# A change to a kernel

A Trainium2 kernel in raw Bass. Each change is traced through the code before it is run; then its result is given, and at the end why.

## The inputs

From the reference program:

~~~python
D_MODEL = 1024
BATCH = 1
SEQ = 256
DEPTH = 2
CHUNK = 64
N_MIXERS = 2
GLA_HEADS = 4
GLA_DK = D_MODEL // 2
GLA_DV = D_MODEL
GLA_DK_HEAD = GLA_DK // GLA_HEADS
GLA_DV_HEAD = GLA_DV // GLA_HEADS
GLA_GATE_RANK = 16
GLA_GATE_TAU = 16.0
GLA_IN_WIDTH = 2 * GLA_DK + 2 * GLA_DV + GLA_GATE_RANK
ATT_HEADS = 16
ATT_HEAD_DIM = D_MODEL // ATT_HEADS
LEFT_CHUNKS = 8
BAND = (LEFT_CHUNKS + 1) * CHUNK
MAX_REL = 128
N_REL = 2 * MAX_REL + 1
D_FF = 4 * D_MODEL
DEEPNORM_ALPHA = (2.0 * DEPTH) ** 0.25
DEEPNORM_BETA = (8.0 * DEPTH) ** -0.25
LN_EPS = 1e-5
RMS_EPS = 1e-6
NEG_INF = -1e30
N_GLA_LAYERS = (DEPTH + 1) // 2
N_ATT_LAYERS = DEPTH // 2
DEPTH_2 = 1
POOL_WIDTH = D_MODEL // 2
POOL_GROUPS = 4
POOL_GROUP_DIM = POOL_WIDTH // POOL_GROUPS
POOL_WINDOWS = (2, 4, 8, 16)
N_HEADS = 8
HEAD_DIM = 64
ATTN_WIDTH = N_HEADS * HEAD_DIM
ROT_DIM = HEAD_DIM // 4
ROPE_THETA = 500000.0
IDX_HEADS = 8
IDX_DIM = 64
TOPK_MAX = 256
Q_BLOCK = 128
N_BRANCH = 2
D_FF_2 = 2816
def setup_inputs(seed=0):
    out = dict(first_inputs(seed))
    for name, value in second_inputs(seed + 1).items():
        if name != "x":
            out[name + "_2"] = value
    return out
def setup_inputs(seed=0):
    import zlib
    import numpy as np
    out = dict(_drawn_inputs(seed))
    spreads = {}
    factors = {'gla_b_gk': 4.377,
     'gla_g_norm': 6.865,
     'att_b_in': 4.776,
     'att_rel_bias': 4.151,
     'conv_b_2': 4.264}
    for name, (base, spread) in spreads.items():
        noise = np.random.default_rng([zlib.crc32(name.encode()), seed]).standard_normal(out[name].shape)
        drawn = base * np.exp(spread * noise) if base else spread * noise
        out[name] = __import__('jax').numpy.asarray(drawn.astype(out[name].dtype))
    for name, factor in factors.items():
        out[name] = (out[name] * factor).astype(out[name].dtype)
    return out
~~~

## The kernel

This version passes the check below. Parts that the changes do not touch are left out, as marked.

~~~python
from contextlib import ExitStack
import numpy as np
import concourse.bass as bass
from concourse import mybir
F32 = mybir.dt.float32
F32R = mybir.dt.float32r
I32 = mybir.dt.int32
ACT = mybir.ActivationFunctionType
ALU = mybir.AluOpType
AX = mybir.AxisListType
P = 128
D = 1024
# ... lines 13 to 34 left out
CW = 2048
N_RAW, N_SPLIT, N_ADA_RING = 3, 3, 3
ADA_COLS = 6 * D
ADA_CHUNKS = KT * ADA_COLS // CW
HALF = 512
# ... lines 40 to 55 left out
J_MIX, J_MERGE, J_OUT2, J_CONV = 97, 116, 120, 124
# ... lines 57 to 64 left out
W = {name: i for i, name in enumerate(USES)}
# ... lines 66 to 79 left out
HELD = (J_MLP0 + 1, J_ATT + 1, J_MLP1 + 1, J_MIX + 1, J_CONV + 1)
# ... lines 81 to 87 left out
def build(nc, weights, ada, vecs, x_in, x_rows, ln_rows, final_row, w_gk2, rel_bias, pool_w, rope, pool_count, out):
    with ExitStack() as ctx:
# ... lines 90 to 99 left out
        weight_hi = [sb(f"weight_hi{i}", [P, CW], F32R) for i in range(N_SPLIT)]
        weight_lo = []
# ... lines 102 to 112 left out
        act_hi = sb("act_hi", [P, KT, S], F32R)
        act_lo = sb("act_lo", [P, KT, S], F32R)
# ... lines 115 to 118 left out
        ident = sb("ident", [P, P])
# ... lines 120 to 124 left out
        ones_sq = sb("ones_sq", [P, P])
# ... lines 126 to 155 left out
        def bank(w):
            return work[w % 2]
# ... lines 158 to 219 left out
        N_BIAS = 4
# ... lines 221 to 268 left out
        MLPS = ((D_FF // 256, 2, J_MLP0, "up0_", 0), (D_FF // 256, 2, J_MLP1, "up1_", 16), (FT2, 1, J_CONV, "cv", 32))
# ... lines 270 to 285 left out
        bias_full = [sem(f"bias_full{i}") for i in range(N_BIAS)]
        tables_in = [sem(f"tables_in{i}") for i in range(3)]
        hi_full = [sem(f"hi_full{i}") for i in range(N_SPLIT)]
        lo_full = [sem(f"lo_full{i}") for i in range(N_SPLIT)]
        chunk_done = sem("chunk_done")
# ... lines 291 to 295 left out
        c_exp, c_done, c_summed, c_row_in, y_bank, normed, act_normed, shift_in, x_turned, v_done, ss_in, var_in, row_pow, full_in = (
            sem(n) for n in ("c_exp", "c_done", "c_summed", "c_row_in", "y_bank", "normed", "act_normed", "shift_in", "x_turned", "v_done", "ss_in", "var_in", "row_pow", "full_in"))
# ... lines 298 to 321 left out
        def emptied(w):
            return bank_free[w % 2], w // 2
# ... lines 324 to 333 left out
        def x_ready(at, t=0):
            return lambda k: (lo_in, LO_AT[at] + KT * t + k + 1)
# ... lines 336 to 339 left out
        def sync_program(e):
# ... lines 341 to 343 left out
            for j, size in enumerate(SIZES):
                if j < N_RAW:
                    e.wait_ge(ada_used, (1, 3, 5)[j])
                else:
                    e.wait_ge(lo_full[j % N_SPLIT], (j - N_RAW) // N_SPLIT + 1)
# ... lines 349 to 356 left out
        def tensor_program(e):
            def mm(o, a, b, start=False):
                return e.matmul(o, a, b, start=start, stop=False, skip_group_check=True)
# ... lines 360 to 371 left out
            def chunk(j, outs, m_hi, m_lo, nk=KT, wide=256, ready=None):
                at = products(j, outs, m_hi, m_lo, nk, wide, True, False)
                e.wait_ge(hi_full[j % N_SPLIT], j // N_SPLIT + 1)
                for n in range(len(outs)):
                    for k in range(nk):
                        o, one, two, _, start = at(n, k)
                        if ready and n == 0:
                            e.wait_ge(*ready(k))
                        mm(o, *one, start=start)
                        mm(o, *two)
                e.wait_ge(lo_full[j % N_SPLIT], j // N_SPLIT + 1)
                for n in range(len(outs)):
                    for k in range(nk):
                        o, _, _, three, _ = at(n, k)
                        last = mm(o, *three)
                last.then_inc(chunk_done, 1)
            def chunk_by_k(j, w, ready):
                e.wait_ge(*emptied(w))
                at = products(j, work_tiles(w), act_hi, act_lo, KT, 256, True, False)
                e.wait_ge(hi_full[j % N_SPLIT], j // N_SPLIT + 1)
                for k in range(KT):
                    e.wait_ge(*ready(k))
                    for n in range(2):
                        o, one, two, _, start = at(n, k)
                        mm(o, *one, start=start)
                        mm(o, *two)
                e.wait_ge(lo_full[j % N_SPLIT], j // N_SPLIT + 1)
# ... lines 399 to 401 left out
                last.then_inc(chunk_done, 1)
            def rows_of(j, at, t, n, m_hi, m_lo, k0, nk, fresh, lo):
                w = (weight_lo if lo else weight_hi)[j % N_SPLIT][:, 0:nk * D].rearrange("p (k n) -> p k n", k=nk)
                ts, c = slice(t * P, (t + 1) * P), slice(n * HALF, (n + 1) * HALF)
# ... lines 406 to 413 left out
            def row_half(j, at, t, m_hi, m_lo, k0, nk, fresh):
                e.wait_ge(hi_full[j % N_SPLIT], j // N_SPLIT + 1)
                for n in range(2):
                    rows_of(j, at, t, n, m_hi, m_lo, k0, nk, fresh, False)
                e.wait_ge(lo_full[j % N_SPLIT], j // N_SPLIT + 1)
# ... lines 419 to 421 left out
            def row_chunk(j, at, m_hi, m_lo, k0, nk, fresh):
                e.wait_ge(hi_full[j % N_SPLIT], j // N_SPLIT + 1)
# ... lines 424 to 426 left out
                e.wait_ge(lo_full[j % N_SPLIT], j // N_SPLIT + 1)
# ... lines 428 to 430 left out
                last.then_inc(chunk_done, 1)
            def tail(at, inputs, nk, between=None):
# ... lines 433 to 436 left out
                if between:
                    between()
                e.wait_ge(*two)
                e.wait_ge(hi_full[j2 % N_SPLIT], j2 // N_SPLIT + 1)
                for n in range(2):
                    rows_of(j2, at, 0, n, b_hi, b_lo, b0, nk, False, False)
                    if n == 0:
                        e.wait_ge(lo_full[j2 % N_SPLIT], j2 // N_SPLIT + 1)
                    rows_of(j2, at, 0, n, b_hi, b_lo, b0, nk, False, True).then_inc(y_bank, 1)
                for n in range(2):
                    rows_of(j1, at, 1, n, a_hi, a_lo, a0, nk, False, False)
                    last = rows_of(j1, at, 1, n, a_hi, a_lo, a0, nk, False, True)
                    if n:
                        last.then_inc(chunk_done, 1)
                    rows_of(j2, at, 1, n, b_hi, b_lo, b0, nk, False, False)
                    rows_of(j2, at, 1, n, b_hi, b_lo, b0, nk, False, True).then_inc(chunk_done if n else y_bank, 1)
            def last_tail(inputs):
# ... lines 454 to 460 left out
                e.wait_ge(hi_full[j2 % N_SPLIT], j2 // N_SPLIT + 1)
                for n in range(2):
                    rows_of(j2, 5, 0, n, b_hi, b_lo, 0, 1, False, False)
                    if n == 0:
                        e.wait_ge(lo_full[j2 % N_SPLIT], j2 // N_SPLIT + 1)
                    rows_of(j2, 5, 0, n, b_hi, b_lo, 0, 1, False, True).then_inc(y_bank, 1)
                rows_of(j1, 5, 1, 1, a_hi, a_lo, 0, 1, False, False)
                rows_of(j1, 5, 1, 1, a_hi, a_lo, 0, 1, False, True).then_inc(chunk_done, 1)
                for n in range(2):
                    rows_of(j2, 5, 1, n, b_hi, b_lo, 0, 1, False, False)
                    rows_of(j2, 5, 1, n, b_hi, b_lo, 0, 1, False, True).then_inc(chunk_done if n else y_bank, 1)
            def turn(at, t):
                for n in range(2):
                    e.wait_ge(*rows_normed(at, t, n))
                    for k in range(4 * n, 4 * n + 4):
# ... lines 476 to 509 stand in the diff
                return [(y_acc[:, first + i, :], 2 + (first + i) // 2) for i in range(n)]
            def project(j, w):
                e.wait_ge(*emptied(w))
                chunk(j, work_tiles(w), act_hi, act_lo)
            def first_mods(f):
                slot = f % N_ADA_RING
                raw = ada_raw[slot][:, :].rearrange("p (k n) -> p k n", k=KT)
                e.wait_ge(ada_full[slot], 16 * (f // N_ADA_RING + 1))
                if f >= 2:
                    e.wait_ge(u_mods, f - 1)
                for x in range(2):
                    c = slice(x * P, (x + 1) * P)
                    for k in range(U_ROWS, KT):
                        mm(ps[:, 6 + f % 2, c], raw[:, k, c], c_act[:, k:k + 1].broadcast_to([P, P]),
                           start=(x == 0 and k == U_ROWS))
                e.wait_ge(ada_used, f + 1)
                for x in range(2):
                    last = mm(ps[:, 6 + f % 2, x * P:(x + 1) * P], ada_acc[:, (2 * f + x) * P:(2 * f + x + 1) * P], ones_sq[:, :])
                last.then_inc(u_summed, 1)
            def first_chunk(j, outs, wide, tiles):
                at = products(j, outs, act_hi, act_lo, KT, wide, True, False)
                e.wait_ge(hi_full[j], 1)
                e.wait_ge(lo_full[j], 1)
                for k in tiles:
                    e.wait_ge(lo_in, LO_U + k + 1)
                    for n in range(len(outs)):
                        o, one, two, three, start = at(n, k)
                        mm(o, *one, start=start)
                        mm(o, *two)
                        last = mm(o, *three)
                return last
            e.wait_ge(consts_in, 5)
            for _ in range(U_BUSY):
                e.matmul(ps[:, 5, 0:P], ones_sq[:, :], ident[:, :], start=True, stop=True, skip_group_check=True)
# ... lines 544 to 555 left out
            for j, outs, wide, _ in first:
                first_chunk(j, outs, wide, (KT - 1,)).then_inc(chunk_done, 1)
# ... lines 558 to 560 left out
            for h in range(GLA_H):
                last = e.matmul(gate_ps[:, h, :], g_w2[:, h * P:(h + 1) * P], g_gk[0:GLA_RANK, :], start=True, stop=True,
                                skip_group_check=True)
# ... lines 564 to 566 left out
            def gla_scores(h):
# ... lines 568 to 571 left out
                for t in range(ST):
                    c = slice(t * P, (t + 1) * P)
                    e.matmul(a_ps[:, t, :], g_kn[:, h, c], g_q[:, h, c], start=True, stop=True, skip_group_check=True)
                    e.matmul(a_ps[:, 2 + t, :], g_kp[:, h, c], g_qn[:, h, c], start=True, stop=True,
                             skip_group_check=True)
# ... lines 577 to 583 left out
            def gla_states(h):
# ... lines 585 to 590 left out
                for c in (0, 2, 1):
                    p0 = CHUNK * (c % 2)
                    last = e.matmul(u_ps[:, U_AT[c], :], ket_of[h][p0:p0 + CHUNK, c // 2, :],
                                    g_v[p0:p0 + CHUNK, c // 2, h * GLA_DV:(h + 1) * GLA_DV], start=True, stop=True,
                                    skip_group_check=True)
# ... lines 596 to 644 left out
            e.wait_ge(*emptied(W["o0"]))
            e.wait_ge(*emptied(W["o1"]))
# ... lines 647 to 651 left out
            out0_half(0, 1).then_inc(chunk_done, 1)
# ... lines 653 to 657 left out
            out0_half(1, 1).then_inc(chunk_done, 1)
# ... lines 659 to 661 left out
            turn(0, 0)
            keep_busy("up0_0", 10)
            turn(0, 1)
            keep_busy("up0_0", 5)
            def up_down(m, at):
                n_blocks, tiles, _, _, h0 = MLPS[m]
# ... lines 668 to 671 left out
                chunk_by_k(up_chunk(m, 0), up_use(m, 0), x_ready(at))
                project(up_chunk(m, 1), up_use(m, 1))
                for i in range(2, n_blocks - 1):
                    down(i - 2)
                    project(up_chunk(m, i), up_use(m, i))
                project(up_chunk(m, n_blocks - 1), up_use(m, n_blocks - 1))
                down(n_blocks - 3)
                if m == 2:
                    last_tail([((hid_lo_in, h0 + i + 1), hid_hi[m][i % 2], hid_lo[m][i % 2])
                               for i in (n_blocks - 2, n_blocks - 1)])
                else:
# ... lines 683 to 689 stand in the diff
                sp = ps[:, 2 + h % 2, 0:3 * P]
                if h >= 2:
                    e.wait_ge(biased, 2 * (n - 1))
                e.matmul(sp[:, 0:P], qs[rows, k, 0:P], ks[rows, k, 0:P], start=True, stop=True, skip_group_check=True)
                e.matmul(sp[:, P:3 * P], qs[rows, k, P:S], ks[rows, k, :], start=True, stop=True,
                         skip_group_check=True).then_inc(s_done, 1)
            def att_turn(n, h, s_sb, ready):
# ... lines 697 to 699 left out
                e.wait_ge(*ready)
                for a in range(3):
                    last = e.matmul(pp[:, a, :], s_sb[h % 2][:, a * P:(a + 1) * P], ident[:, :], is_transpose=True,
                                    start=True, stop=True, skip_group_check=True)
                last.then_inc(turned, 1)
            def values2(h):
                n, vs, pt_sb = ATT_H + h, m_v, m_pt
                e.wait_ge(*evacuated(W["mv1"]))
# ... lines 708 to 714 left out
                e.matmul(o[:, 0:P], vs[:, 0, vh], pt[:, 0, :], start=True, stop=False, skip_group_check=True)
                e.matmul(o[:, P:S], vs[:, 0, vh], pt[:, 1, :], start=False, stop=False, skip_group_check=True)
                e.matmul(o[:, P:S], vs[:, 1, vh], pt[:, 2, :], start=False, stop=True,
                         skip_group_check=True).then_inc(pv_done, 1)
# ... lines 719 to 724 left out
            def values1(p):
# ... lines 726 to 730 left out
                for i in range(2):
# ... lines 732 to 735 left out
                    last = e.matmul(o[:, i, 1, :], pt[:, 2, :], at_v[:, 1, vh], start=False, stop=True,
                                    skip_group_check=True)
# ... lines 738 to 748 left out
            for slot in range(ATT_PAIRS):
                heads = (2 * slot, 2 * slot + 1)
                for h in heads:
                    scores1(h)
                if slot < 6:
                    project(J_ATT + 4 + slot, W[f"qk{slot + 2}"])
                else:
                    v_half(J_ATT + 10, slot - 6, W[f"av{slot - 4}"])
                if 0 <= slot - 2 < 4:
                    turn_out(slot - 2)
                if 0 <= slot - 1 < 4:
                    values1(slot - 1)
# ... lines 761 to 767 left out
            e.wait_ge(*emptied(W["y0"]))
            e.wait_ge(*emptied(W["y1"]))
# ... lines 770 to 776 left out
            out1_half(0, 1).then_inc(chunk_done, 1)
            turn_out(6)
            turn_out(7)
            out1_half(1, 1).then_inc(chunk_done, 1)
            e.wait_ge(pt_in, ATT_H)
            tail(2, [((lo_in, LO_ATT + 2 * i + 2), at_hi, at_lo, 2 * i) for i in (2, 3)], 2)
            turn(2, 0)
            keep_busy("up1_0", 8)
            turn(2, 1)
            keep_busy("up1_0", 4)
# ... lines 787 to 794 stand in the diff
                    e.wait_ge(roped, 3 * n)
                e.matmul(ps[:, 7, 0:x.shape[1] * S].rearrange("p (a t) -> p a t", a=x.shape[1]), rot_t, x, start=True,
                         stop=True, skip_group_check=True).then_inc(rope_done, 1)
            def index_scores(h):
# ... lines 799 to 804 left out
                e.matmul(sp[:, 0:P], m_iq[rows, n, 0:P], m_ik[rows, 0:P], start=True, stop=True, skip_group_check=True)
                e.matmul(sp[:, P:3 * P], m_iq[rows, n, P:S], m_ik[rows, :], start=True, stop=True,
                         skip_group_check=True).then_inc(idx_done, 1)
            jx = J_MIX + 2
            wh, wl = (x[jx % N_SPLIT][:, 0:KT * INDEX_W].rearrange("p (k n) -> p k n", k=KT)
                      for x in (weight_hi, weight_lo))
            e.wait_ge(*emptied(W["idx"]))
            e.wait_ge(hi_full[jx % N_SPLIT], jx // N_SPLIT + 1)
            e.wait_ge(lo_full[jx % N_SPLIT], jx // N_SPLIT + 1)
            for k in range(KT):
                for o, c in ((bank(W["idx"])[:, 0:S], slice(0, P)), (bank(W["idx"])[0:IDX_H, S:2 * S], slice(P, INDEX_W))):
                    mm(o, wh[:, k, c], act_hi[:, k, :], start=(k == 0 and c.start == 0))
                    mm(o, wh[:, k, c], act_lo[:, k, :])
                    last = mm(o, wl[:, k, c], act_hi[:, k, :])
            last.then_inc(chunk_done, 1)
            project(J_MIX + 3, W["iq0"])
            e.wait_ge(*evacuated(W["idx"]))
            for t in range(ST):
                last = e.matmul(iw_ps[:, t, :], m_iw_rows[0:IDX_H, t * P:(t + 1) * P], ident[0:IDX_H, 0:IDX_H],
                                is_transpose=True, start=True, stop=True, skip_group_check=True)
# ... lines 825 to 844 left out
            def pool_half(half):
                w = W[f"pool{half}"]
                e.wait_ge(*emptied(w))
                e.wait_ge(pooled, 2 * half + 2)
                for i in range(2):
                    g = 2 * half + i
                    last = e.matmul(bank(w)[:, i * S:(i + 1) * S], m_pw[:, g, :], m_up[:, g, :], start=True, stop=True,
                                    skip_group_check=True)
# ... lines 853 to 872 left out
            for h in range(2):
# ... lines 874 to 877 left out
                chunk(J_MERGE + 2 * h, y_tiles(0, 4), m_mix_hi, m_mix_lo, nk=4, wide=512,
                      ready=(lambda k: (mix_lo_in, k + 1)) if h == 0 else None)
# ... lines 880 to 883 left out
                chunk(J_MERGE + 2 * h + 1, y_tiles(4, 4), m_o_hi, m_o_lo, nk=4, wide=512,
                      ready=(lambda k: (att_out, k + 1)) if h == 0 else None)
# ... lines 886 to 896 left out
        def scalar_program(e):
            own = Steps(act_step)
            def split_hi(j):
                r, h, size = j % N_RAW, j % N_SPLIT, SIZES[j]
                e.wait_ge(raw_full[r], 16 * (j // N_RAW + 1))
                if j >= N_SPLIT:
                    e.wait_ge(chunk_done, j - N_SPLIT + 1)
                e.activation(weight_hi[h][:, 0:size], weight_raw[r][:, 0:size], ACT.Copy).then_inc(hi_full[h], 1)
            def evacuate(j, w, dst, src, scale=1.0):
                e.wait_ge(chunk_done, j + 1)
# ... lines 907 to 911 left out
            def input_hi(at):
                for k in range(KT):
# ... lines 914 to 916 left out
                    if k % 4 < 2:
                        e.activation(act_hi[:, k, :], turned_pair(at, k), func, bias=bias, scale=scale).then_inc(hi_in, 1)
                        e.activation(square[:, k, :], turned_pair(at, k), func, bias=bias, scale=scale).then_inc(hi_in, 1)
                    else:
                        e.wait_ge(full_in, FULL_AT[at] + k // 4 * 2 + k % 4 - 1)
                        e.activation(act_hi[:, k, :], square[:, k, :], ACT.Copy).then_inc(hi_in, 1)
            def input_hi_half(at, t):
                ts = slice(t * P, (t + 1) * P)
                e.wait_ge(x_turned, 4 * at + 2 * t + 1)
                for k in range(4):
                    src = turned_tile(at, t, k)
                    scale, bias, func = modulation(at, k)
                    e.activation(act_hi[:, k, ts], src, func, bias=bias, scale=scale).then_inc(hi_in, 1)
# ... lines 930 to 932 left out
                for k in range(4, KT):
                    e.wait_ge(full_in, FULL_AT[at] + 4 * t + k - 3)
                    e.activation(act_hi[:, k, ts], full[:, k, :], ACT.Copy).then_inc(hi_in, 1)
            def norm_rows(at, t, n):
                z = dev_rows[:, t, n * HALF:(n + 1) * HALF]
                e.wait_ge(shift_in, SHIFT_AT[at] + t + 1)
                e.activation(z, z, ACT.Identity, bias=row_root[:, t, 2:3],
                             scale=row_root[:, t, 1:2]).then_inc(act_normed, 1)
# ... lines 941 to 949 left out
            for k in range(KT):
                scale, bias = norm_scale[:, 0, k:k + 1], mod(0, 0, k)
                e.wait_ge(u_mods, k + 1)
                e.activation(act_hi[:, k, :], dev[:, k, :], ACT.Identity, bias=bias, scale=scale).then_inc(hi_in, 1)
# ... lines 954 to 959 left out
            e.wait_ge(chunk_done, 3)
# ... lines 961 to 1000 left out
            def v_out(j, w, dst, t):
                e.wait_ge(*((chunk_done, j + 2) if t else (v_done, V_PAIRS.index(j) + 1)))
                e.activation(dst, bank(w), ACT.Copy).then_inc(bank_free[w % 2], 1)
            def sigmoid_half(j, n):
                e.wait_ge(*((chunk_done, j + 2) if n % 2 else (v_done, V_PAIRS.index(j) + 1)))
# ... lines 1006 to 1049 left out
            for n in range(2):
                norm_rows(0, 0, n)
            split_hi(HELD[0])
            norm_rows(0, 1, 1)
            input_hi(0)
            def mlp(m):
                n_blocks = MLPS[m][0]
                h0 = MLPS[m][4]
                def hidden(i):
                    e.wait_ge(*evacuated(up_use(m, i)))
                    if i >= 2:
                        e.wait_ge(chunk_done, down_chunk(m, i - 2) + 1)
# ... lines 1062 to 1067 left out
                for i in range(2, n_blocks - 1):
# ... lines 1069 to 1071 left out
                last = down_chunk(m, n_blocks - 1)
                split_hi(last)
                hidden(n_blocks - 1)
                split_hi(last + 1)
            mlp(0)
# ... lines 1077 to 1084 stand in the diff
                j = J_ATT + 2 + n
                dst, first = (at_q, at_k)[n % 2], n // 2 * 2 + (n % 2) * KT
                e.wait_ge(chunk_done, j + 1)
# ... lines 1088 to 1119 left out
            for slot in range(ATT_PAIRS):
                heads = (2 * slot, 2 * slot + 1)
# ... lines 1122 to 1161 left out
            e.wait_ge(chunk_done, J_MIX + 3)
            e.activation(m_ik[:, :], bank(W["idx"])[:, 0:S], ACT.Copy).then_inc(ik_in, 1)
# ... lines 1164 to 1216 left out
            for h in range(2):
                split_hi(J_MERGE + 2 * h + 2)
                split_hi(J_MERGE + 2 * h + 3)
                for i in range(2):
                    c = slice(4 * h + 2 * i, 4 * h + 2 * i + 2)
                    e.wait_ge(merge_sum, 2 * h + i + 1)
                    e.wait_ge(chunk_done, J_MERGE)
                    e.activation(act_hi[:, c, :], dev[:, c, :], ACT.Copy).then_inc(merge_cast, 1)
# ... lines 1225 to 1235 left out
            def conv(i, mid=None):
                w, p = W[f"cv{i}"], i % 2
                e.wait_ge(chunk_done, up_chunk(2, i) + 1)
# ... lines 1239 to 1249 left out
                if i >= 2:
                    e.wait_ge(chunk_done, down_chunk(2, i - 2) + 1)
# ... lines 1252 to 1268 left out
        def vector_program(e):
            own = Steps(dve_step)
            def split_lo(j, part=0, parts=1):
                r, h, n = j % N_RAW, j % N_SPLIT, SIZES[j] // parts
                a, b = part * n, (part + 1) * n
                e.wait_ge(hi_full[h], j // N_SPLIT + 1)
                if j in MOVED and part == parts - 1:
                    c, a = slice(a, b - HALF), b - HALF
                    if c.start < c.stop:
                        e.tensor_tensor(weight_lo[h][:, c], weight_raw[r][:, c], weight_hi[h][:, c].bitcast(F32),
                                        ALU.subtract)
                c, at = slice(a, b), ASIDE if j in MOVED and part == parts - 1 else 0
                ins = e.tensor_tensor(weight_lo[h][:, a + at:b + at], weight_raw[r][:, c], weight_hi[h][:, c].bitcast(F32),
                                      ALU.subtract)
                if part == parts - 1:
                    ins.then_inc(lo_full[h], 1)
            ada_at = [0]
            def ada_chunk():
                n = ada_at[0]
                ada_at[0] += 1
                (layer, which), q, slot = MODS[(n - KT) // 4], (n - KT) % 4, n % N_ADA_RING
                e.wait_ge(ada_full[slot], 16 * (n // N_ADA_RING + 1))
                e.wait_ge(c_row_in, 1)
                for x in range(2):
                    raw, col = ada_raw[slot][:, x * D:(x + 1) * D], KT * which + 2 * q + x
                    ins = e.scalar_tensor_tensor(out=raw, in0=raw, scalar=1.0, in1=c_row[:, :], op0=ALU.mult, op1=ALU.mult,
                                                 accum_out=mods[layer][:, col:col + 1])
                ins.then_inc(ada_used, 1)
            def add_bias(layer, which, kinds=1):
                w, b = kinds * KT, VEC["b_ada"] + 48 * layer + KT * which
                m = mods[layer][:, KT * which:KT * which + w]
                e.wait_ge(ada_used, mods_end(layer, which + kinds - 1))
                e.tensor_tensor(m, m, vec[:, b:b + w], ALU.add).then_inc(mods_in, 1)
            def gate_columns(at):
                layer, which = GATE_MODS[at]
                b = VEC["b_ada"] + 48 * layer + KT * which
                m = mods[layer][:, KT * which:KT * which + KT]
                e.wait_ge(ada_used, mods_end(layer, which))
                e.scalar_tensor_tensor(out=m, in0=m, scalar=1.0, in1=vec[:, b:b + KT], op0=ALU.add,
                                       op1=ALU.add).then_inc(gates_in, 1)
            def first_input():
# ... lines 1310 to 1321 left out
                for f in range(KT):
                    slot = f % N_ADA_RING
# ... lines 1324 to 1327 left out
                    e.wait_ge(ada_full[slot], 16 * (f // N_ADA_RING + 1))
# ... lines 1329 to 1348 left out
            def input_lo(at, between=None):
                def residue(k):
# ... lines 1351 to 1355 left out
                    e.tensor_tensor(act_lo[:, k, :], square[:, k, :], act_hi[:, k, :].bitcast(F32),
# ... lines 1357 to 1359 left out
                for a in (0, 4):
                    if a and between:
                        between()
                    e.wait_ge(x_turned, 4 * at + 3 + a // 4)
                    for k in (a + 2, a + 3):
# ... lines 1365 to 1371 stand in the diff
                def residue(k):
                    e.wait_ge(hi_in, HI_AT[at] + 12 * t + (2 * k + 2 if k < 4 else k + 5))
                    if k >= 4:
                        e.wait_ge(full_in, FULL_AT[at] + 4 * t + k - 3)
                    e.tensor_tensor(act_lo[:, k, ts], full[:, k, :], act_hi[:, k, ts].bitcast(F32),
                                    ALU.subtract).then_inc(lo_in, 1)
                for k in range(4):
                    residue(k)
                    if k == 0:
                        e.wait_ge(x_turned, 4 * at + 2 * t + 2)
                    if t:
# ... lines 1383 to 1388 stand in the diff
                g0, b0 = VEC["ln_g"] + KT * idx, VEC["ln_b"] + KT * idx
                lg, lb = vec[:, g0:g0 + KT], vec[:, b0:b0 + KT]
                e.wait_ge(*ready)
# ... lines 1392 to 1397 left out
            def ln_part(at, t, n, between=None):
# ... lines 1399 to 1410 left out
                if between:
                    between()
# ... lines 1413 to 1419 left out
            def ln_shift(at, t):
                e.wait_ge(row_pow, ROOT_AT[at] + t + 1)
                e.tensor_scalar(row_root[:, t, 2:3], mean_var[:, t, 0:1], row_root[:, t, 1:2], -1.0, ALU.mult,
                                ALU.mult).then_inc(shift_in, 1)
            def ln_first(at):
# ... lines 1425 to 1432 stand in the diff
                e.wait_ge(ln_rows_in, 32 * 4)
                steps = []
                for n in range(2):
# ... lines 1436 to 1471 left out
            e.wait_ge(dve_step, n)
            n = own.of(e.reciprocal(c_act[:, :], c_act[:, :]))
            e.wait_ge(dve_step, n)
# ... lines 1475 to 1480 stand in the diff
                                ALU.add).then_inc(gate_read, 1)
            split_lo(3)
# ... lines 1483 to 1520 left out
            def gla_mask(h):
                e.wait_ge(scored, h + 1)
                e.wait_ge(gla_consts_in, 10)
                if h >= 2:
                    e.wait_ge(zeros_in, h - 1)
                e.copy_predicated(a_of[h], fwd_v.bitcast(I32), a_ps[:, 0:2, :]).then_inc(a_masked, 1)
                e.wait_ge(a_masked, 2 * h + 1)
                e.copy_predicated(a_of[h], bwd_v.bitcast(I32), a_ps[:, 2:4, :]).then_inc(a_masked, 1)
# ... lines 1529 to 1538 left out
            def gate_product(n):
                w, sg = W[f"g{n}"], g_sg[:, n % 2, n // 2 * HALF:(n // 2 + 1) * HALF]
                e.wait_ge(sig_in, n + 1)
                e.tensor_tensor(sg, sg, bank(w), ALU.mult).then_inc(bank_free[w % 2], 1)
# ... lines 1543 to 1550 left out
            def out_residue(h):
                e.wait_ge(cast_in, 2 * h + 2)
                for i in range(2):
                    k = 2 * h + i
                    e.scalar_tensor_tensor(out=gla_lo[:, k, :], in0=gla_turned_ps[:, i, :], scalar=v_of("g_norm", k),
# ... lines 1556 to 1568 stand in the diff
            split_lo(10)
            gla_mask(1)
            gla_states(0)
            ada_chunk()
            split_lo(11)
            gate_product(2)
# ... lines 1575 to 1585 stand in the diff
            out_residue(0)
# ... lines 1587 to 1607 stand in the diff
            ln_second(0)
            split_lo(J_OUT0 + 4, 1, 4)
            split_lo(J_OUT0 + 4, 2, 4)
            input_lo(0, lambda: split_lo(J_OUT0 + 4, 3, 4))
            split_lo(HELD[0])
            def mlp(m):
                n_blocks, h0 = MLPS[m][0], MLPS[m][4]
                def hidden(i):
                    w, p = up_use(m, i), i % 2
                    e.wait_ge(chunk_done, up_chunk(m, i) + 1)
# ... lines 1618 to 1631 left out
                if m == 0:
                    ada_chunk()
                residual(2 * m)
                if m == 0:
                    ada_chunk()
# ... lines 1637 to 1664 stand in the diff
                sp, s, b = ps[:, 2 + h % 2, 0:3 * P], at_s[h % 2], at_bias[h % N_BIAS]
                e.wait_ge(s_done, h + 1)
                e.wait_ge(bias_masked, h + 1)
# ... lines 1668 to 1714 left out
            for slot in range(ATT_PAIRS):
                for h in (2 * slot, 2 * slot + 1):
                    softmax1(h)
                if 0 <= slot - 2 < 4:
                    scale_out(slot - 2)
# ... lines 1720 to 1727 stand in the diff
            scale_out(5)
            split_lo(J_OUT1 + 2)
            out_residue1(4)
# ... lines 1731 to 1739 left out
            ln_second(2)
            input_lo(2)
            split_lo(HELD[2])
            mlp(1)
            ln_variance(0, [ln_part(3, 0, n) for n in range(2)])
            last_rows(0, last_scaled(0))
            step = ln_part(3, 1, 0, lambda: square_root(3, 0))
# ... lines 1747 to 1757 stand in the diff
                cb, sb_ = (v.unsqueeze(1).broadcast_to([P, m, S]) for v in (cos_t, sin_t))
                e.wait_ge(*at)
                e.wait_ge(tables_in[0], 16)
# ... lines 1761 to 1873 left out
            for h in range(2):
                c = slice(4 * h, 4 * h + 4)
                e.wait_ge(chunk_done, J_MERGE + 2 * h + 1)
# ... lines 1877 to 1880 left out
                e.wait_ge(chunk_done, J_MERGE + 2 * h + 2)
# ... lines 1882 to 1965 left out
        def gpsimd_program(e):
            own = Steps(pool_step)
            loaded = [0]
            def load_ada(n=1):
                for i in range(loaded[0], min(loaded[0] + n, DEPTH * ADA_CHUNKS)):
                    if i >= N_ADA_RING:
                        e.wait_ge(u_summed if i < KT + N_ADA_RING else ada_used, i - N_ADA_RING + 1)
                    e.dma_start(ada_raw[i % N_ADA_RING][:, :], ada[i]).then_inc(ada_full[i % N_ADA_RING], 16)
                    loaded[0] = i + 1
# ... lines 1975 to 2004 left out
            e.memset(ones_sq[:, :], 1.0).then_inc(consts_in, 1)
            e.memset(minus_half[:, :], -0.5).then_inc(consts_in, 1)
            e.memset(rms_eps[:, :], RMS_EPS).then_inc(consts_in, 1)
            e.memset(ident[:, :], 0.0).then_inc(consts_in, 1)
# ... lines 2009 to 2025 left out
            load_ada(KT)
# ... lines 2027 to 2030 left out
            load_ada(4)
# ... lines 2032 to 2034 left out
            load_ada()
            head_power(1)
            load_ada(3)
            head_power(2)
            load_ada()
            head_power(3)
            load_ada(3)
# ... lines 2042 to 2044 left out
            load_ada(3)
            load_ln_rows(1)
            load_ada(2)
# ... lines 2048 to 2054 stand in the diff
            load_gate_row(2)
            def load_bias(h):
                r = h % N_BIAS
                if h >= N_BIAS:
                    e.wait_ge(biased, 2 * (h - N_BIAS) + 2)
                else:
                    e.wait_ge(chunk_done, J_ATT)
                e.dma_start(at_bias[r][:, :], rel_bias[h]).then_inc(bias_full[r], 16)
            def mask_bias(h):
                r = h % N_BIAS
                e.wait_ge(bias_full[r], 16 * (h // N_BIAS + 1))
                e.memset(at_bias[r][0:CHUNK, S - CHUNK:S], NEG).then_inc(bias_masked, 1)
            for h in range(N_BIAS):
                load_bias(h)
            for h in range(N_BIAS - 1):
                mask_bias(h)
            for h in range(N_BIAS, ATT_H):
                load_bias(h)
# ... lines 2073 to 2084 stand in the diff
                ln_power(7 + 2 * t, t)
                rms_power(8 + 2 * t, t)
            e.wait_ge(chunk_done, J_MIX)
# ... lines 2088 to 2106 left out
        def _(e):
            sync_program(e)
        @block.tensor
        def _(e):
            tensor_program(e)
        @block.scalar
        def _(e):
            scalar_program(e)
        @block.vector
        def _(e):
            vector_program(e)
        @block.gpsimd
        def _(e):
# ... lines 2120 to 2237 left out
~~~

## The check

Each version is built for the chip and then run in the instruction-level simulator with its race detector on. The run must end, and the outputs must be finite and agree with the reference within bounds. A version can fail by a data race, a semaphore race, a deadlock, NaN or inf, wrong values, a read of memory that it has not written, or a refusal by the build. The simulator fills memory that was never written with NaN and refuses most reads of bytes that still belong to an earlier tile.

## Change 1, to the kernel above

~~~diff
--- before.py
+++ after.py
@@ -476,34 +476,58 @@
                         last = e.matmul(turned_tile(at, t, k), dev_rows[:, t, k * P:(k + 1) * P], ident[:, :],
                                         is_transpose=True, start=True, stop=True, skip_group_check=True)
                     last.then_inc(x_turned, 1)
-            def keep_busy(use, n):
-                e.wait_ge(*emptied(W[use]))
-                for _ in range(n):
-                    e.matmul(bank(W[use])[:, 0:P], ones_sq[:, :], ident[:, :], start=True, stop=True, skip_group_check=True)
-            def v_half(j, t, w, ready=None, turn_at=None, before=None):
+            def v_half(j, t, w, ready=None, turn_at=None):
                 ts = slice(t * P, (t + 1) * P)
                 e.wait_ge(*emptied(w))
                 for c in range(2):
                     wh, wl = (x[(j + c) % N_SPLIT][:, 0:CW].rearrange("p (k n) -> p k n", k=4) for x in (weight_hi, weight_lo))
-                    e.wait_ge(hi_full[(j + c) % N_SPLIT], (j + c) // N_SPLIT + 1)
                     if turn_at and turn_at[1] == 2 * c:
                         turn(turn_at[0], 1)
+                    e.wait_ge(hi_full[(j + c) % N_SPLIT], (j + c) // N_SPLIT + 1)
                     for k in range(4):
                         if ready:
                             e.wait_ge(*ready(4 * c + k))
                         mm(bank(w), act_hi[:, 4 * c + k, ts], wh[:, k, :], start=(c == k == 0))
                         mm(bank(w), act_lo[:, 4 * c + k, ts], wh[:, k, :])
                     e.wait_ge(lo_full[(j + c) % N_SPLIT], (j + c) // N_SPLIT + 1)
-                    if turn_at and turn_at[1] == 2 * c + 1:
-                        if before:
-                            before()
-                        turn(turn_at[0], 1)
                     for k in range(4):
                         last = mm(bank(w), act_hi[:, 4 * c + k, ts], wl[:, k, :])
                     if t:
                         last.then_inc(chunk_done, 1)
                 if t == 0:
                     last.then_inc(v_done, 1)
+            def keep_busy(use, n):
+                e.wait_ge(*emptied(W[use]))
+                for _ in range(n):
+                    e.matmul(bank(W[use])[:, 0:P], ones_sq[:, :], ident[:, :], start=True, stop=True, skip_group_check=True)
+            def mixer_values(j):
+                ws = [[x[(j + c) % N_SPLIT][:, 0:CW].rearrange("p (k n) -> p k n", k=4) for x in (weight_hi, weight_lo)]
+                      for c in range(2)]
+                def high(t, c):
+                    ts, ready = slice(t * P, (t + 1) * P), x_ready(3, t)
+                    e.wait_ge(hi_full[(j + c) % N_SPLIT], (j + c) // N_SPLIT + 1)
+                    for k in range(4):
+                        e.wait_ge(*ready(4 * c + k))
+                        mm(bank(W[f"mv{t}"]), act_hi[:, 4 * c + k, ts], ws[c][0][:, k, :], start=(c == k == 0))
+                        mm(bank(W[f"mv{t}"]), act_lo[:, 4 * c + k, ts], ws[c][0][:, k, :])
+                def low(t, c):
+                    ts = slice(t * P, (t + 1) * P)
+                    e.wait_ge(lo_full[(j + c) % N_SPLIT], (j + c) // N_SPLIT + 1)
+                    for k in range(4):
+                        last = mm(bank(W[f"mv{t}"]), act_hi[:, 4 * c + k, ts], ws[c][1][:, k, :])
+                    return last
+                e.wait_ge(*emptied(W["mv0"]))
+                high(0, 0)
+                low(0, 0)
+                high(0, 1)
+                keep_busy("mv1", 6)
+                turn(3, 1)
+                keep_busy("mv1", 3)
+                high(1, 0)
+                low(1, 0).then_inc(chunk_done, 1)
+                high(1, 1)
+                low(0, 1).then_inc(v_done, 1)
+                low(1, 1).then_inc(chunk_done, 1)
             def work_tiles(w, n=2):
                 return [(bank(w)[:, i * S:(i + 1) * S], w % 2) for i in range(n)]
             def y_tiles(first, n):
@@ -683,7 +707,9 @@
                     tail(at + 1, [((hid_lo_in, h0 + i + 1), hid_hi[m][i % 2], hid_lo[m][i % 2], 0)
                                   for i in (n_blocks - 2, n_blocks - 1)], tiles)
             up_down(0, 0)
+            keep_busy("av0", 5)
             turn(1, 0)
+            keep_busy("av0", 4)
             def att_scores(n, h, qs, ks):
                 p0 = HD * (h % 2)
                 rows, k = slice(p0, p0 + HD), h // 2
@@ -787,8 +813,7 @@
             up_down(1, 2)
             keep_busy("mv0", 15)
             turn(3, 0)
-            v_half(J_MIX, 0, W["mv0"], x_ready(3, 0), (3, 3), lambda: keep_busy("mv1", 9))
-            v_half(J_MIX, 1, W["mv1"], x_ready(3, 1))
+            mixer_values(J_MIX)
             def rope(n, x, at):
                 e.wait_ge(*at)
                 if n:
@@ -1077,8 +1102,8 @@
             for n in range(2):
                 norm_rows(1, 0, n)
             input_hi_half(1, 0)
+            norm_rows(1, 1, 1)
             split_hi(HELD[1])
-            norm_rows(1, 1, 1)
             input_hi_half(1, 1)
             def qk(n):
                 w = W[f"qk{n}"]
@@ -1365,7 +1390,7 @@
                         full_value(at, k, square[:, k, :], turned_pair(at, k))
                     for k in range(a, a + 4):
                         residue(k)
-            def input_lo_half(at, t):
+            def input_lo_half(at, t, between=None):
                 ts = slice(t * P, (t + 1) * P)
                 if t == 0 and at < 3:
                     e.wait_ge(scale_in, at + 1)
@@ -1383,6 +1408,8 @@
                         e.wait_ge(hi_in, HI_AT[at] + k + 9)
                         e.wait_ge(lo_in, LO_AT[at] + k + 5)
                     full_value(at, k + 4, full[:, k + 4, :], turned_tile(at, t, k + 4))
+                if between:
+                    between()
                 for k in range(4, KT):
                     residue(k)
             def ln_scales(idx, layer, sc, sh, ready):
@@ -1425,8 +1452,9 @@
                 ln_variance(0, [ln_part(at, 0, n) for n in range(2)])
                 step = ln_part(at, 1, 0, lambda: ln_shift(at, 0))
                 ln_variance(1, [step, ln_part(at, 1, 1)])
-            def ln_second(at):
-                ln_shift(at, 1)
+            def ln_second(at, shift=True):
+                if shift:
+                    ln_shift(at, 1)
                 z = dev_rows[:, 1, 0:HALF]
                 e.tensor_scalar(z, z, mean_var[:, 1, 0:1], row_root[:, 1, 1:2], ALU.subtract, ALU.mult).then_inc(normed, 1)
             def last_scaled(t):
@@ -1475,6 +1503,8 @@
             e.tensor_tensor(c_act[:, :], c_act[:, :], vec[:, VEC["c"]:VEC["c"] + KT], ALU.mult).then_inc(c_done, 1)
             ada_at[0] = KT
             first_input()
+            ada_chunk()
+            ada_chunk()
             e.wait_ge(gate_done, 1)
             for h in range(GLA_H):
                 e.tensor_scalar(g_la[:, h * S:(h + 1) * S], gate_ps[:, h, :], v_of("b_gk", h), None,
@@ -1556,13 +1586,11 @@
                                            in1=gla_hi[:, k, :].bitcast(F32), op0=ALU.mult,
                                            op1=ALU.subtract).then_inc(lo_in, 1)
             split_lo(7)
-            ada_chunk()
             gate_product(0)
             decayed_q(1)
             decayed_k(1)
             split_lo(8)
             gate_product(1)
-            ada_chunk()
             split_lo(9)
             gla_mask(0)
             ada_chunk()
@@ -1575,11 +1603,13 @@
             gla_mask(2)
             ada_chunk()
             gate_columns(0)
+            gla_mask(3)
             gated_head(0)
-            gla_mask(3)
+            ada_chunk()
             gla_states(1)
             split_lo(12)
             gate_product(3)
+            ada_chunk()
             ada_chunk()
             gated_head(1)
             split_lo(13)
@@ -1587,21 +1617,19 @@
             ada_chunk()
             split_lo(14)
             out_residue(1)
-            ada_chunk()
             gla_states(2)
             ada_chunk()
             gated_head(2)
             gla_states(3)
             ada_chunk()
             split_lo(15)
+            ada_chunk()
             gated_head(3)
             out_residue(2)
-            ada_chunk()
             add_bias(0, 3)
-            ada_chunk()
+            add_bias(0, 4)
             out_residue(3)
             split_lo(J_OUT0 + 3)
-            add_bias(0, 4)
             ln_scales(0, 0, 4, 3, (mods_in, 2))
             ln_first(0)
             split_lo(J_OUT0 + 4, 0, 4)
@@ -1637,28 +1665,25 @@
                 for i in range(2, n_blocks - 1):
                     split_lo(up_chunk(m, i) + 2)
                     hidden(i)
-                    if (m, i) in ((0, 4), (0, 13), (1, 8)):
-                        gate_columns(3 if m else 1 + (i == 13))
-                    if m == 1 and 3 <= i < 7:
+                    if (m, i) in ((0, 4), (1, 8)):
+                        gate_columns(2 * m + 1)
+                    if m == 0 or 3 <= i < 7:
+                        ada_chunk()
+                    if m == 0 and i == 4:
                         ada_chunk()
                     split_lo(up_chunk(m, i) + 3)
-                    if m == 0 and i < 4:
-                        ada_chunk()
-                    elif m == 0:
-                        ada_chunk()
-                        if i % 2 == 0 and i < n_blocks - 2:
-                            ada_chunk()
                 last = down_chunk(m, n_blocks - 1)
                 split_lo(last)
                 hidden(n_blocks - 1)
                 if m == 0:
                     add_bias(1, 0, 2)
+                    gate_columns(2)
                 split_lo(last + 1)
             mlp(0)
             ln_scales(1, 1, 1, 0, (mods_in, 3))
             ln_first(1)
-            input_lo_half(1, 0)
-            ln_second(1)
+            input_lo_half(1, 0, lambda: ln_shift(1, 1))
+            ln_second(1, False)
             split_lo(HELD[1])
             input_lo_half(1, 1)
             def softmax1(h):
@@ -1720,8 +1745,7 @@
                 if 0 <= slot - 3 < 4:
                     out_residue1(slot - 3)
                 split_lo(J_ATT + 6 + slot)
-                if slot < 4:
-                    ada_chunk()
+                ada_chunk()
             add_bias(1, 3)
             add_bias(1, 4)
             scale_out(4)
@@ -1747,11 +1771,10 @@
             ln_variance(1, [step, ln_part(3, 1, 1)])
             input_lo_half(3, 0)
             last_rows(1, last_scaled(1))
-            split_lo(HELD[3], 0, 2)
             square_root(3, 1)
-            split_lo(HELD[3], 1, 2)
             rms_second(3)
             input_lo_half(3, 1)
+            split_lo(HELD[3])
             def rope(n, x, at):
                 m = x.shape[1]
                 a, b = rope_tmp[0][:, 0:m, :], rope_tmp[1][:, 0:m, :]
@@ -2048,7 +2071,7 @@
             store_gate(1)
             load_ada(2)
             load_gate_row(1)
-            load_ada(13)
+            load_ada(9)
             store_gate(2)
             for t in range(ST):
                 ln_power(3 + t, t)
@@ -2073,12 +2096,14 @@
                 mask_bias(h - 1)
                 if h == N_BIAS + 1:
                     load_ln_rows(2)
+                if h > N_BIAS and h % 2:
                     load_ada()
             mask_bias(ATT_H - 1)
+            load_ada(2)
             for t in range(ST):
                 ln_power(5 + t, t)
             load_ln_rows(3)
-            load_ada(4)
+            load_ada(1)
             store_gate(3)
             load_gate_row(3)
             for t in range(ST):
~~~

### Trace

1. The hunks, in order.
- `v_half`: loses `before` and the odd-`turn_at` branch, and `turn` moves ahead of the `hi_full` wait. `keep_busy` moves below it. `mixer_values` is new (banks of mv0/mv1, `v_done`, `chunk_done`).
- PE before attention: `keep_busy("av0", …)` on both sides of `turn(1, 0)`.
- PE before the mixer: two `v_half` calls become `mixer_values(J_MIX)`.
- ACT: `norm_rows(1, 1, 1)` goes ahead of `split_hi(HELD[1])`.
- DVE: `input_lo_half` gains `between`, and `ln_second` gains `shift`.
- DVE: `ada_chunk` calls move in the GLA part, mlp(0) and the attention slots; `gla_mask(3)` goes before `gated_head(0)`; `gate_columns(2)` goes to the end of mlp(0).
- DVE: `split_lo(HELD[3])` becomes whole and later.
- GpSimd: `load_ada(13)` becomes 9, with loads spread over the bias loop.

2. `mixer_values`, weight slots. J_MIX = 97, so chunks 97 and 98 sit in slots 1 and 2. Uses of chunk 97 are high(0,0), low(0,0), high(1,0), low(1,0), and only the last increments `chunk_done`, to 98. Uses of chunk 98 end with low(1,1), which takes it to 99. The old pair of `v_half` calls also gave two increments and one `v_done`. The Trainium skill's tensor-engine page says matmuls complete in program order, so each increment covers the earlier readers of its slot.

3. `mixer_values`, PSUM. mv0 starts with `start=(c == k == 0)` in high(0,0), and mv1 in high(1,0). `keep_busy("mv1", …)` writes mv1 with start=True before that, after waiting `emptied`. Could a start clear the other sum? `bank(w)` is `work[w % 2]`, and the group scheme already gives two consecutive uses different work tiles. As the PSUM page states, a clear covers only its own bank. The late low(0,1) adds to mv0, whose bits no later start touches. `v_done` follows low(0,1), the last write of mv0, so its evacuation reads a complete sum.

4. Does PE wait on something that needs a later PE instruction? high(0,1) waits `hi_full` of 98 before `turn(3, 1)`; the old `(3, 3)` call also waited for it there. The old code waited for `lo_full` of 98 before that turn as well. The new one waits for it only at low(0,1), after high(1,1). DVE now runs `rms_second(3)`, `input_lo_half(3, 1)`, then `split_lo(HELD[3])`: the same order. high(1,k) waits `LO_AT[3] + 8 + k + 1`, produced by that half. Chunk 97 is the `last + 1` of mlp(1), so its lo part is ready early.

5. `v_done` now follows high(1,·), which needs ACT's `input_hi_half(3, 1)`. If ACT evacuated mv0 before that half it would block. Those ACT lines are left out; the old `v_done` also came after `turn(3, 1)`, but this is a remaining risk.

6. `split_lo(HELD[3])` in one part: n = SIZES[98], a = 0, and `lo_full` increments once, as at part 1 of 2. The MOVED branch covers 0 to b − HALF and then the last HALF. Raw slot 2 frees later, only for chunk 101, whose hi split needs `chunk_done` 99 anyway.

7. `keep_busy("av0", …)`: the wait equals the one `v_half` makes, and the next user starts with start=True. The earlier users of that bank are evacuated by mlp(0) work that precedes the tail. Removed odd `turn_at`: the remaining caller with `turn_at` is left out. The moved even branch, ahead of the HELD[1] hi wait, pairs with ACT's reordered `norm_rows(1, 1, 1)`.

8. `ln_shift(1, 1)` runs after the `full_value` calls for k = 4..7, which feed ACT's `input_hi_half(1, 0)`. So ACT finishes that half before `norm_rows` needs the shift. Its wait on `row_pow` also covers the later `ln_second(1, False)` read of `row_root[:, 1, 1:2]`. The `between` wait on `row_pow` rests on `ln_power(4, 1)`, which follows statistics already issued.

9. `ada_chunk` counts, n from 8. GLA, new: 2 after `first_input`, then 1 (mask 0), 1 (states 0), 1 (mask 2) gives n = 13 at `gate_columns(0)`, which needs one full group, 12. Then 1, 2, 1, 1, 1, 1 gives n = 20 before `add_bias(0, 3)` and `(0, 4)`. mlp(0): 2 before the loop → 22; i = 2, 3 → 24, `gate_columns(1)` at i = 4 needs 24; two at i = 4 → 26; i = 5..14 → 36. `add_bias(1, 0, 2)` needs 32 and `gate_columns(2)` 36. Eight attention slots → 44, which serves `add_bias(1, 3)` and `(1, 4)`. mlp(1) i = 3..6 → 48 before i = 8. These ends assume the layer order of MODS, which the old placement fits too.

10. Loads. Printed old total: 8+4+1+3+1+3+3+2+2+13+1+4 = 45, so 3 of the 48 are in left-out lines (a ring fill would fit). New: 9 + 6 (h = 5, 7, …, 15) + 2 + 1 = 18, the same as 13 + 1 + 4. Before `store_gate(2)` 39 are loaded; the last, i = 38, waits `ada_used` ≥ 36, reached at i = 14 of mlp(0), and then gate 2 follows.

11. Bias loop. At h = 5, i = 39 waits 37, the end of slot 0. At h = 7, i = 40 waits 38, end of slot 1. At h = 15, i = 44 waits 42, end of slot 5. Slot 3 consumes index 39, loaded at h = 5; slot 7 consumes 43, loaded at h = 13. Head 5 needs mask 5 from h = 6, behind a load released by slot 0; heads 14 and 15 need masks behind a load released by slot 5. No cycle. Then i = 45, 46 wait 43, 44, and i = 47 waits 45 at i = 3 of mlp(1).

12. GLA order. The extra `ada_chunk` before `gla_states(1)` is index 13, and GpSimd's printed loads before `head_power(1)` total 13, plus the unseen three. If all three came later and `head_power(1)` needed `gla_states(1)`, that would be a cycle; with them ahead, 16 are loaded and it closes. `gla_mask(3)` waits `scored` 4 and `zeros_in` 2; it already preceded `gla_states(1)`, and only a left-out dependence on `gated_head(0)` could stop it.

13. Forecast: no certain fault. The riskiest change is the `ada_chunk` reordering against the loads; the waits `ada_used` ≥ i − 2 close it wherever the counts are printed. A deadlock in the left-out lines is the main alternative.

Verdict before the run: it passes the check (chance of passing: 77 in 100).

### Result

The version passed the check.

## Why change 1 passed

A near version deadlocked:

~~~text
DeadlockException: Deadlock detected!
simulate(): machine quiescent with 14 timeline(s) still parked — deadlock:
  Core 0: DVE waits for an instruction of its own.
  Core 0: DVE is stuck at I-9610 (TensorTensor, kernel.py:1326): ada_used (Sem135) is 19 and must be >= 20. DVE I-9728 (TensorScalarPtr, kernel.py:1319) would add 1, but comes 67 instructions after this wait, on the same engine; 27 more instructions would add to it.
  Core 0: SP is stuck at I-188 (DMACopy, kernel.py:349): lo_full1 (Sem130) is 5 and must be >= 6. DVE I-9615 (TensorTensor, kernel.py:1306) w
~~~

From that version to this one:

~~~diff
--- before.py
+++ after.py
@@ -1606,4 +1606,5 @@
             gla_mask(3)
             gated_head(0)
+            ada_chunk()
             gla_states(1)
             split_lo(12)
~~~

The place that could most easily break is the count of `ada_chunk()` calls ahead of `add_bias(0, 4)`, which waits with `e.wait_ge(ada_used, mods_end(layer, which + kinds - 1))`. `ada_used` is raised by DVE itself on this path, so a chunk issued after the wait cannot release it.

Before the change, 19 chunks preceded `add_bias(0, 3)`, and one more stood between it and `add_bias(0, 4)`, which therefore had 20. The change moves both biases together. By then the new order has issued 8 + 2 + 3 (masks 0 and 2, `gla_states(0)`) + 7 = 20. One of those 7 is the `ada_chunk()` after `gated_head(0)`.

The near version lacks exactly that line. Its message says that `ada_used` is 19 and must be >= 20, that DVE waits for itself, and that the next increment comes 67 instructions later. The stuck TensorTensor is likely that of `add_bias(0, 4)`, since the message gives no call. The parked SP wait on `lo_full1` is likely downstream, through a `split_lo` behind the stuck instruction.

The rule comes from the code and the message: a wait on an engine's own count needs all its increments earlier in that engine's program. The totals agree: 19 + 28 remaining is 47 in the near version, against 48 here.

On a chip. No chip run of this version is shown, and a pass in the simulator leaves that open.

The trace in hindsight. The forecast was right. Step 9 decided it: its 20 before the biases is correct, and the near message confirms the bound, which the step did not state for them.

Step 11 is false in "heads 14 and 15 need masks behind a load released by slot 5". Mask 14 is issued at h = 15, before that trip's `load_ada()`, so the last load ahead of it is i = 43, waiting for 41, from slot 4. Mask 15 alone is behind i = 44.

Step 13 credits the ring wait, `ada_used` ≥ i − 2; the near failure was the count before a bias.

Steps 5, 7, 9, 10 and 12 rested on left-out lines or assumed group ends. The pass settles in the simulator the deadlock doubts of steps 5 and 12.

To carry over. When work items that raise a semaphore are moved within one engine's program, recount how many precede each wait of that same engine on that semaphore, using the old placement to recover a bound that is not printed.
